# A change to a kernel

A Trainium2 kernel in raw Bass. Each change is traced through the code before it is run; then its result is given, and at the end why.

## The inputs

From the reference program:

~~~python
D_MODEL = 1024
BATCH = 1
SEQ = 512
DEPTH = 1
CHUNK = 64
Q_BLOCK = 128
SB_HEADS = 8
SB_HD = 64
SB_DIM = SB_HEADS * SB_HD
ML_HEADS = 4
ML_HD = 128
ML_DIM = ML_HEADS * ML_HD
CONV_W = 4
MEM_LEN = 256
MEM_HEADS = 4
MEM_HD = 128
MEM_DIM = MEM_HEADS * MEM_HD
N_BRANCH = 3
N_KEYS = 128
N_EXPERTS = N_KEYS * N_KEYS
PEER_HEADS = 8
PEER_QDIM = 256
PEER_HALF = PEER_QDIM // 2
PEER_TOPK = 16
PEER_BLOCK = 128
EPS = 1e-6
IN_COLS = 3 * SB_DIM + 3 * ML_DIM + 2 * ML_HEADS + ML_DIM + MEM_DIM + N_BRANCH * D_MODEL
kernel_name = "hybrid_stickbreak_mlstm_memxattn_peer"
_drawn_inputs = setup_inputs
def setup_inputs(seed: int = 0) -> dict:
    key = jax.random.key(seed)
    ks = jax.random.split(key, 26)
    def nrm(k, shape, scale):
        return jax.random.normal(k, shape, jnp.float32) * scale
    L = DEPTH
    return {
        "x": nrm(ks[0], (BATCH, SEQ, D_MODEL), 1.0),
        "mem": nrm(ks[1], (BATCH, MEM_LEN, D_MODEL), 1.0),
        "g_mix": 1.0 + nrm(ks[2], (L, D_MODEL), 0.1),
        "w_in": nrm(ks[3], (L, D_MODEL, IN_COLS), D_MODEL ** -0.5),
        "b_igate": nrm(ks[4], (L, ML_HEADS), 0.1),
        "b_fgate": 3.0 + nrm(ks[5], (L, ML_HEADS), 0.5),
        "conv_w": nrm(ks[6], (L, CONV_W, 2 * ML_DIM), 0.5),
        "conv_b": nrm(ks[7], (L, 2 * ML_DIM), 0.02),
        "ml_norm_g": 1.0 + nrm(ks[8], (L, ML_HD), 0.1),
        "mem_norm_g": 1.0 + nrm(ks[9], (L, D_MODEL), 0.1),
        "w_mem_kv": nrm(ks[10], (L, D_MODEL, 2 * MEM_DIM), D_MODEL ** -0.5),
        "q_norm_g": 1.0 + nrm(ks[11], (L, MEM_HD), 0.1),
        "k_norm_g": 1.0 + nrm(ks[12], (L, MEM_HD), 0.1),
        "w_sb_o": nrm(ks[13], (L, SB_DIM, D_MODEL), SB_DIM ** -0.5),
        "w_ml_o": nrm(ks[14], (L, ML_DIM, D_MODEL), ML_DIM ** -0.5),
        "w_mem_o": nrm(ks[15], (L, MEM_DIM, D_MODEL), MEM_DIM ** -0.5),
        "b_gate": nrm(ks[16], (L, N_BRANCH * D_MODEL), 0.1),
        "w_out": nrm(ks[17], (L, D_MODEL, D_MODEL), D_MODEL ** -0.5),
        "g_ffn": 1.0 + nrm(ks[18], (L, D_MODEL), 0.1),
        "w_peer_q": nrm(ks[19], (L, D_MODEL, PEER_HEADS * PEER_QDIM), D_MODEL ** -0.5),
        "peer_k1": nrm(ks[20], (L, PEER_HEADS, N_KEYS, PEER_HALF), PEER_HALF ** -0.5),
        "peer_k2": nrm(ks[21], (L, PEER_HEADS, N_KEYS, PEER_HALF), PEER_HALF ** -0.5),
        "peer_u": nrm(ks[22], (L, N_EXPERTS, D_MODEL), D_MODEL ** -0.5),
        "peer_v": nrm(ks[23], (L, N_EXPERTS, D_MODEL), 0.5),
    }
def setup_inputs(seed=0):
    import zlib
    import numpy as np
    out = dict(_drawn_inputs(seed))
    spreads = {}
    factors = {'b_igate': 64.0, 'conv_b': 3.348, 'q_norm_g': 3.16, 'k_norm_g': 3.259}
    for name, (base, spread) in spreads.items():
        noise = np.random.default_rng([zlib.crc32(name.encode()), seed]).standard_normal(out[name].shape)
        drawn = base * np.exp(spread * noise) if base else spread * noise
        out[name] = __import__('jax').numpy.asarray(drawn.astype(out[name].dtype))
    for name, factor in factors.items():
        out[name] = (out[name] * factor).astype(out[name].dtype)
    return out
~~~

## The kernel

This version passes the check below. Parts that the changes do not touch are left out, as marked.

~~~python
from contextlib import ExitStack
import concourse.bass as bass
import numpy as np
from concourse import mybir
F32 = mybir.dt.float32
F32R = mybir.dt.float32r
BF16 = mybir.dt.bfloat16
U32 = mybir.dt.uint32
ALU = mybir.AluOpType
ACT = mybir.ActivationFunctionType
AX = mybir.AxisListType
P = 128
T = 512
TT = T // P
D = 1024
# ... lines 16 to 21 left out
HD = 128
BANK = 512
# ... lines 24 to 44 left out
SPREAD = 128.0
KEEP = 1.0 - 1.0 / SPREAD
I_T, I_IF, I_N, I_KV, I_G, I_BR, I_OUT, I_PQ = 4, 20, 21, 37, 41, 65, 77, 85
# ... lines 48 to 60 left out
def weights_of(n):
    if n in K_AT:
        return 34 + K_AT.index(n)
    if n < I_IF:
        return (T_AT.index(n) + 8) % NT
    if n == I_IF:
        return n - I_T
    if n < I_KV:
        return n - I_T + 1
    if n in V_AT:
        return 38 + V_AT.index(n)
    return 42 + (n - I_KV - 1) // 2 if n < I_G + GATES_IN_KV else n + 1
# ... lines 73 to 78 left out
C_MIX, C_MEM, C_FFN, C_BGATE, C_CONVW, C_CONVB, C_MLG, C_QG, C_KG, NCOLS = 0, 8, 16, 24, 48, 80, 88, 89, 90, 91
# ... lines 80 to 83 left out
def build(nc, A, out, gates_dram, pre_dram, acts_dram):
    ctx = ExitStack()
    with ctx:
        def sb(name, cols, dt=F32, rows=P):
            return ctx.enter_context(nc.sbuf_tensor(name, [rows, cols], dt))
        def sem(name):
            return ctx.enter_context(nc.semaphore(name))
# ... lines 91 to 119 left out
        w_r = carve_r("w_r", 18432, 4096)
# ... lines 121 to 198 left out
        raw3 = w_raw.rearrange("p (s c) -> p s c", c=D)
        wr4 = w_r.rearrange("p (s w c) -> p s w c", s=2, w=2)
# ... lines 201 to 230 left out
        r_abs, r_f, r_lf, r_b, r_a, r_max, r_m, r_zero = (row(n) for n in range(8))
        r_all3 = r_all.rearrange("p (h t) -> p h t", t=T)
        S_X, S_Q, S_K, S_ML, S_H = 0, 6, 22, 30, 46
# ... lines 234 to 265 left out
        ps = ctx.enter_context(nc.psum_tensor("ps", [P, 8 * BANK], F32))
        def bank(b, n=1):
            return ps[:, b * BANK:(b + n) * BANK]
# ... lines 269 to 279 left out
        def slot_of(n):
            if isinstance(n, int) and 2 <= n < 4:
                return wy4[:, n - 2]
            return wx4[:, n - I_PQ] if isinstance(n, int) and I_PQ <= n < I_PQ + 2 else wr4[:, n % 2]
# ... lines 284 to 292 left out
        squared, rooted = sem("squared"), sem("rooted")
        turned, xT_hi, xT_out, memT_hi, memT_out = (
            sem("turned"), sem("xT_hi"), sem("xT_out"), sem("memT_hi"), sem("memT_out"))
        act_step, dve_step = sem("act_step"), sem("dve_step")
        w_in = [sem(f"w_in{s}") for s in range(4)]
# ... lines 298 to 303 stand in the diff
        pre_out, sig_done, br_used, gated = sem("pre_out"), sem("sig_done"), sem("br_used"), sem("gated")
# ... lines 305 to 314 stand in the diff
        suffix_done, a_ready, y_done, y_out = sem("suffix_done"), sem("a_ready"), sem("y_done"), sem("y_out")
        ml_split_hi, ml_split_lo = sem("ml_split_hi"), sem("ml_split_lo")
# ... lines 317 to 324 stand in the diff
            sem("mpT_out"), sem("my_done"), sem("my_out"))
        h_rooted, h_normed, hT_done, hT_hi, hT_out = (
# ... lines 327 to 343 left out
        def wait_low_w(eng, n, made_by_dve=1):
            if isinstance(n, int):
                made_by_dve = sum(d < n for d in DVE_LOW)
            if isinstance(n, int) and n in DVE_LOW:
                eng.wait_ge(w_lo_dve, made_by_dve + 1)
            elif not isinstance(n, int) or n >= 0:
                eng.wait_ge(w_lo_ready, n + (1 - made_by_dve))
        def wait_low_u(eng, n):
            if isinstance(n, int) and n < N_TOP:
# ... lines 353 to 357 left out
        def _(pool):
# ... lines 359 to 362 left out
            pool.memset(ml_v4[:, :, :, HD:HD + 1], 1.0).then_inc(const_set, 1)
# ... lines 364 to 379 left out
            def low_ws(base, count):
                def four(o, m):
                    for q in range(m):
                        n = base + q
                        pool.wait_ge(w_hi_ready, o * 4 + n)
# ... lines 385 to 392 left out
            def low_one(n):
                pool.tensor_tensor(slot_of(n)[:, 1, :], raw3[:, n % 4, :], slot_of(n)[:, 0, :].bitcast(F32),
# ... lines 395 to 401 left out
            for n in range(2, 6):
                pool.wait_ge(w_hi_ready, n)
# ... lines 404 to 413 left out
            low_ws(I_G + 18, I_PQ - 1 - I_G - 18)
            for n in range(I_PQ, I_PQ + 4):
                if n == I_PQ + 2:
# ... lines 417 to 421 left out
                pool.wait_ge(w_hi_ready, n)
                if n >= I_PQ + 2:
                    pool.wait_ge(item_done, n - 3)
                s_ = slot_of(n)
                pool.tensor_tensor(s_[:, 1, :], raw3[:, n % 4, :], s_[:, 0, :].bitcast(F32),
                                   ALU.subtract).then_inc(w_lo_ready, 1)
            low_ws(I_PQ + 4, ITEMS - I_PQ - 4)
# ... lines 429 to 436 left out
        def _(sp):
            def load_x(i):
                sp.dma_start(xs3[:, i, :], A["x"][i * P:(i + 1) * P, :]).then_inc(x_in[i], 16)
            def load_item(n, s, skip=0, made_by_dve=1):
                wait_low_w(sp, n - 4, made_by_dve)
                w = weights_of(n) if isinstance(n, int) else n + skip
                sp.dma_start(raw3[:, s, :], A["w"][w]).then_inc(w_in[s], 16)
# ... lines 444 to 450 stand in the diff
            load_item(2, 2)
            load_item(3, 3)
            for i in range(MT):
                sp.dma_start(mems3[:, i, :], A["mem"][i * P:(i + 1) * P, :]).then_inc(mem_in[i], 16)
            sp.dma_start(bif[:, :], A["bif"]).then_inc(if_in, 16)
            sp.dma_start(wf_raw.rearrange("p (k c) -> p k c", c=MLH),
                         A["w"][weights_of(I_IF) + 1].rearrange("p (k c) -> p k c", c=P)[:, :, 0:MLH]).then_inc(if_in, 16)
            load_item(4, 0)
            load_item(5, 1)
# ... lines 460 to 463 left out
            for n in range(6, I_IF + 8):
                load_item(n, n % 4)
            with sp.Fori((I_IF + 8) // 4, (I_KV - 1) // 4) as i:
                for s in range(4):
                    load_item(i * 4 + s, s, 1 - I_T, 3)
            sp.wait_ge(rows_made, 1)
            sp.dma_start(acts_dram[0, 0:4, :], r_max).then_inc(row_out, 16)
            loaded = I_KV - 1
            for m in range(24):
                while loaded <= gate_at(m) + 4:
                    load_item(loaded, loaded % 4)
# ... lines 475 to 479 left out
                if m == 20:
                    sp.wait_ge(s_ready, MLH)
                    sp.dma_start(xa3, A["x"].rearrange("(t p) d -> p t d", p=P)).then_inc(xa_in, 16)
# ... lines 483 to 493 left out
            for p in range(4, 12):
                load_item(I_BR + p, (I_BR + p) % 4)
# ... lines 496 to 504 left out
            sp.dma_start(keysT3, A["keysT"]).then_inc(keys_in, 16)
            load_items(I_PQ + 4, ITEMS, len(DVE_LOW))
            def load_u(n, s):
                if not isinstance(n, int) or n >= 4:
                    wait_low_u(sp, n - 4)
                sp.dma_start(u_raw[s], A["u"][n]).then_inc(u_in[s], 16)
            def load_v(n, s):
                at_least(sp, v_lo, n - 3)
                sp.dma_start(vr[:, s, :], A["v"][n]).then_inc(v_in[s], 16)
# ... lines 514 to 587 left out
            for h in range(2):
                c_ = slice(h * BANK, (h + 1) * BANK)
                sp.wait_ge(flushed, TT + h)
                sp.dma_start(out[(TT - 1) * P:TT * P, c_], h3[:, TT - 1, c_]).then_inc(stored, 16)
            sp.wait_ge(stored, 16 * (TT + 1))
        @block.tensor
        def _(pe):
            def turn(dst, src, rows_=P):
                return pe.transpose(dst, src, ident[0:rows_, 0:rows_])
# ... lines 597 to 603 stand in the diff
                                    start=k + w == 0, stop=k == KD - 1 and w == 1)
                ins.then_inc((hi_used, item_done)[w], 1)
            def t_item(n, s, b, act, made_by_dve=1):
                high_ready(n)
# ... lines 608 to 610 left out
            def n_item(n, s, j, b0, act, tiles, made=(None, None)):
                for w in range(2):
                    if w:
                        take_item(n)
                    else:
                        high_ready(n)
                    if made[w] is not None:
                        pe.wait_ge(made[w], j + 1)
                    for k in range(2):
                        for t in range(tiles):
                            ins = pe.matmul(bank(b0 + t), act[:, w, 2 * j + k, t * P:(t + 1) * P],
                                            wr4[:, s, w, k * BANK:(k + 1) * BANK],
# ... lines 623 to 637 left out
            def first_part(j, w, k, side):
                return pe.matmul(bank(t_bank(j))[:, side * 256:side * 256 + 256], wr4[:, j, w, k * P:(k + 1) * P],
# ... lines 640 to 648 left out
            def key_item(q):
                n = K_AT[q]
                for w in range(2):
                    if w:
                        take_item(n)
                    else:
                        high_ready(n)
                    pe.wait_ge((memT_hi, memT_out)[w], 2 * q + 2)
                    for k in range(2):
                        for t in range(MT):
                            ins = pe.matmul(bank(6 + t), mr4[:, w, 2 * q + k, t * P:(t + 1) * P],
                                            wr4[:, n % 2, w, k * BANK:(k + 1) * BANK], start=q + k + w == 0,
                                            stop=q == 3 and k + w == 2, skip_group_check=True)
# ... lines 662 to 681 stand in the diff
            for k in range(KD):
                pe.wait_ge(xT_hi, KD + k + 1)
# ... lines 684 to 734 left out
                n_item(V_AT[j], V_AT[j] % 2, j, 4, mr4, MT)
                gate_item(j)
# ... lines 737 to 743 stand in the diff
                        at = (i * TT + t) * 4
                        ins = turn(bank(6)[:, at:at + 4], r[:, t * P:(t + 1) * P], 4)
                ins.then_inc(cols_turned, 1)
            def causal(s, kt, q0=None):
                q0 = kt if q0 is None else q0
                at = s * 3 * BANK + CAUSAL_AT[kt] + (q0 - kt) * P
# ... lines 750 to 753 left out
            def half(h):
                return slice(SBD * h, SBD * h + SBD)
# ... lines 756 to 797 left out
            pe.wait_ge(cols_out, 1)
# ... lines 799 to 824 left out
            pe.wait_ge(qk_normed, 2)
# ... lines 826 to 847 left out
            def turn_ml():
                pe.wait_ge(ml_normed, 2)
                for h in range(MLH):
# ... lines 851 to 853 left out
                    ins.then_inc(mlT_done, 1)
# ... lines 855 to 874 left out
            def branch(b):
                pe.wait_ge(y_hi, b + 1)
                for i in range(4):
                    n, b0 = I_BR + i, 2 * i
                    if isinstance(b, int) and b == 0:
                        pe.wait_ge(*((mlT_out, 2), (mlT_out, MLH), (mpT_out, NH), (my_out, NH))[i])
# ... lines 881 to 1072 left out
        def _(act):
# ... lines 1074 to 1089 left out
            def high_w(n, q, back=2):
                act.wait_ge(w_in[q], (n // 4 + 1) * 16 if isinstance(n, int) else n * 4 + (16 - 4 * q))
                at_least(act, hi_used, n + 1 - back)
                if n >= back:
                    wait_low_w(act, n - back)
                act.activation(slot_of(n)[:, 0, :], raw3[:, q, :], ACT.Copy, scale=KEEP).then_inc(w_hi_ready, 1)
            def high_x(k, side):
                act.wait_ge(turned, side * KD + k // 2 * 2 + 2)
                act.activation(side_of(xr4[:, 0], k, side), x_part(k, side), ACT.Copy,
                               scale=cols[:, C_MIX + k:C_MIX + k + 1]).then_inc(xT_hi, 1)
# ... lines 1100 to 1102 left out
            act.wait_ge(w_in[1], 16)
            act.activation(wr4[:, 1, 0, :], raw3[:, 1, :], ACT.Copy, scale=KEEP).then_inc(w_one_hi, 1)
# ... lines 1105 to 1107 left out
            high_w(2, 2, back=4)
            square_x(2)
            square_x(3)
            act.wait_ge(squared, 1)
            act.activation(roots[:, 0:TT], sums[:, 0:TT], ACT.Sqrt, bias=eps_col[:, :],
                           scale=1.0 / D).then_inc(rooted, 1)
            high_w(3, 3, back=4)
            def mem_high(k):
                act.wait_ge(turned, 2 * KD + k + 2)
                for i in (k, k + 1):
                    act.activation(mr4[:, 0, i, :], mem_part(i), ACT.Copy,
                                   scale=cols[:, C_MEM + i:C_MEM + i + 1]).then_inc(memT_hi, 1)
                for i in (k, k + 1):
                    act.wait_ge(memT_hi, i + 1)
                    act.activation(mem_scaled[:, i, :], mr4[:, 0, i, :].bitcast(F32), ACT.Copy,
                                   scale=SPREAD - 1.0).then_inc(mem_far, 1)
# ... lines 1124 to 1126 left out
            for n in (4, 5):
                high_w(n, n % 4, back=4)
            for i in range(MT):
# ... lines 1130 to 1137 stand in the diff
                act.activation(projT3[:, 8 + g, :], conv_out[:, g % 2, :], ACT.Silu).then_inc(silu_done, 1)
            for n in range(7, I_IF + 3):
                if n == I_IF:
                    act.wait_ge(if_in, 32)
                    act.wait_ge(w_in[I_IF % 4], (I_IF // 4 + 1) * 16)
                    link(act.activation(raw3[:, I_IF % 4, :].rearrange("p (k c) -> p k c", c=P)[:, :, 32:32 + MLH],
                                        wf_raw.rearrange("p (k c) -> p k c", c=MLH), ACT.Copy))
                high_w(n, n % 4)
                if n in SILU_BEHIND:
                    silu(SILU_BEHIND[n])
            act.wait_ge(if_rows, 1)
# ... lines 1149 to 1155 stand in the diff
                    if n > I_N + 2:
                        high_w(n, n % 4)
                    if (b, j) in SILU_AFTER:
# ... lines 1159 to 1167 stand in the diff
                return ps[:, s * 3 * BANK:s * 3 * BANK + CAUSAL]
            def ln_pair(p):
                act.wait_ge(z_ready, p + 1)
                link(act.activation(lk[0], region(0), ACT.Abs))
                for h in range(2):
                    if h == 1:
                        act.wait_ge(abs_ready, p + 1)
                    link(act.activation(lk[h], lk[h], ACT.Exp, scale=-1.0))
                    act.activation(lk[h], lk[h], ACT.Ln, bias=1.0).then_inc(ln_ready, 1)
# ... lines 1177 to 1179 left out
            def exp_part(h):
                act.wait_ge(suffix_done, h + 1)
                at_least(act, y_done, h // 2)
                act.activation(aw[h % 2], region(h % 2), ACT.Exp).then_inc(a_ready, 1)
            def high_ws(*ns):
                for n in ns:
                    high_w(n, n % 4)
            def split_high(h):
                act.activation(projR3[:, h, :], projT3[:, 8 + h, :], ACT.Copy, scale=1.0 / SPREAD).then_inc(ml_split_hi, 1)
                act.activation(projR3[:, 4 + h, :], projT3[:, 12 + h, :], ACT.Copy, scale=KEEP).then_inc(ml_split_hi, 1)
            act.wait_ge(silu_done, 8)
            act.preload_act_table_set("natural_log_exp_and_others")
            for p in range(PAIRS):
# ... lines 1193 to 1197 left out
                exp_part(2 * p)
                exp_part(2 * p + 1)
# ... lines 1200 to 1206 stand in the diff
                act.wait_ge(d_ready, h + 1)
                act.activation(ew[h], ew[h], ACT.Exp, scale=-1.0).then_inc(e_ready, 1)
# ... lines 1209 to 1211 left out
            act.activation(ml_o, ml_o, ACT.Sigmoid).then_inc(ml_factors, 1)
            high_ws(I_G + 20, I_G + 21, I_G + 22)
            act.wait_ge(qk_normed, 2)
            for h in range(NH):
                act.wait_ge(qkT_done, h + 1)
# ... lines 1217 to 1223 stand in the diff
            act.activation(y_r[:, 0:2048], y_sbT, ACT.Copy, scale=1.0 / SPREAD).then_inc(y_hi, 1)
            high_ws(I_G + 23)
            def mem_exp(h):
                act.wait_ge(mmax_ready, h + 1)
                at_least(act, mpT_done, h - 1)
                for t in range(TT):
                    at = (h % 2) * 2 * BANK + t * MEM
                    d = 8 + (h % 2) * 4 + t
                    ins = act.activation(probs[h % 2][:, t * MEM:(t + 1) * MEM], ps[:, at:at + MEM], ACT.Exp,
                                         bias=den[:, (h % 2) * 4 + t:(h % 2) * 4 + t + 1], accum_out=den[:, d:d + 1])
# ... lines 1234 to 1237 left out
            for h in range(NH):
# ... lines 1239 to 1244 left out
                elif h == 2:
                    for q in range(MLH):
                        act.wait_ge(mlT_done, q + 1)
                        act.activation(yT[1][:, q, :], bank(q), ACT.Copy,
                                       scale=cols[:, C_MLG:C_MLG + 1]).then_inc(mlT_out, 1)
            high_ws(I_G + 25)
            act.wait_ge(mlT_out, MLH)
            act.activation(y_r[:, 4096:6144], y_mlT, ACT.Copy, scale=1.0 / SPREAD).then_inc(y_hi, 1)
            high_w(I_BR + 2, (I_BR + 2) % 4)
            act.wait_ge(my_out, NH)
            act.wait_ge(y_lo, 1)
            act.activation(y_r[:, 8192:10240], y_memT, ACT.Copy, scale=1.0 / SPREAD).then_inc(y_hi, 1)
            def gate_of(p):
                act.wait_ge(pre_back[p % 4], p // 4 * 16 + 16)
                for e in range(2):
                    pre = gate_s3[:, p % 4, e * T:(e + 1) * T]
                    b_ = C_BGATE + 2 * p + e
                    ins = act.activation(pre, pre, ACT.Sigmoid, bias=cols[:, b_:b_ + 1])
                ins.then_inc(sig_done, 1)
            def merged_hi(q):
                act.wait_ge(br_used, 18 + 2 * q)
                act.activation(merged_r[:, q * D:(q + 1) * D], bank(2 * q, 2), ACT.Copy,
                               scale=1.0 / SPREAD).then_inc(m_hi, 1)
            for p in range(12):
                if p == 0:
                    gate_of(0)
                else:
                    high_w(I_BR + p + 2, (I_BR + p + 2) % 4)
# ... lines 1273 to 1278 left out
            def square_h(b, t):
                c_ = S_H + 4 * (1 - b) + t
                act.wait_ge(h_out, b * TT + t + 1)
                return act.activation(junk[:, 0:BANK], h3[:, t, b * BANK:(b + 1) * BANK], ACT.Square,
                                      accum_out=sums[:, c_:c_ + 1])
            link(act.activation(roots[:, 60:61], eps_col[:, :], ACT.Sqrt))
            for n in range(I_OUT + 3, I_OUT + 7):
# ... lines 1286 to 1296 stand in the diff
                link(square_h(1, t))
                act.activation(roots[:, c_], sums[:, c_], ACT.Sqrt, bias=sums[:, S_H + 8 + t:S_H + 9 + t],
                               scale=1.0 / (D * SPREAD * SPREAD)).then_inc(h_rooted, 1)
# ... lines 1300 to 1302 left out
            act.activation(hs3[:, TT - 1, BANK:D], h3[:, TT - 1, BANK:D], ACT.Copy,
                           scale=rstd[:, S_H + TT - 1:S_H + TT]).then_inc(h_scaled_act, 1)
            for k in range(KD):
                act.wait_ge(hT_done, k + 1)
                act.activation(hr4[:, 0, k, :], block_bank(k), ACT.Copy, scale=g_small[:, k:k + 1]).then_inc(hT_hi, 1)
            for n in range(I_PQ + 2, I_PQ + 4):
                high_w(n, n % 4, back=4)
# ... lines 1310 to 1313 left out
            def high_u(n, s):
                act.wait_ge(u_in[s], (n - s) * 4 + 16 if isinstance(n, int) else n * 4 + (16 - 4 * s))
                at_least(act, u_done, n - 3)
                act.activation(u2[s][:, 0, :], u_raw[s], ACT.Copy, scale=KEEP).then_inc(u_hi, 1)
            def query(n):
                act.wait_ge(item_done, I_PQ + n + 1)
                at_least(act, score_done, n - 3)
                act.activation(qryT3[:, n % 4, :], bank(query_bank(n)), ACT.Copy).then_inc(pq_out, 1)
                if 2 <= n < 14:
                    high_w(I_PQ + n + 2, (I_PQ + n + 2) % 4)
# ... lines 1324 to 1327 left out
            def gelu(n, s):
                act.wait_ge(u_done, n + 1)
                if not isinstance(n, int) or n >= 4:
                    act.wait_ge(act_stored[s], (n - s) * 4 if isinstance(n, int) else n * 4 - 4 * s)
# ... lines 1332 to 1337 left out
            def gate_exp(t):
                act.wait_ge(cand_top, t + 1)
                act.activation(lists[t % 2].gate, lists[t % 2].gate, ACT.Exp).then_inc(cand_exp, 1)
# ... lines 1341 to 1370 left out
            def prepare(n, s):
                act.wait_ge(v_in[s], (n - s) * 4 + 16 if isinstance(n, int) else n * 4 + (16 - 4 * s))
                at_least(act, down_done, n - 3)
                act.activation(v2[s][:, 0, :], vr[:, s, :], ACT.Copy, scale=KEEP).then_inc(v_hi, 1)
                act.wait_ge(w_full, n + 1)
                act.activation(w2[:, s, 0, :], wf[:, s % 2, :], ACT.Copy, scale=1.0 / SPREAD).then_inc(w_hi, 1)
# ... lines 1377 to 1390 left out
        def _(dve):
# ... lines 1392 to 1394 left out
                ins.then_inc(dve_step, 1)
                dve.wait_ge(dve_step, steps[0])
# ... lines 1397 to 1403 stand in the diff
            dve.wait_ge(params_in, 16)
            dve.tensor_scalar(qg_scaled[:, :], cols[:, C_QG:C_QG + 1], HD_SCALE, None, ALU.mult)
            dve.tensor_scalar(g_small[:, :], cols[:, C_FFN:C_FFN + KD], 1.0 / SPREAD, None, ALU.mult)
            link(dve.tensor_scalar(key_cols[:, 0:2 * KD], cols[:, C_MIX:C_MIX + 2 * KD], SPREAD, None, ALU.mult))
# ... lines 1408 to 1415 stand in the diff
                dve.wait_ge(x_far, n + 1)
                dve.wait_ge(xT_hi, n // 2 * 2 + 2)
# ... lines 1418 to 1426 left out
            dve.tensor_tensor(wr4[:, 1, 1, :], raw3[:, 1, :], wr4[:, 1, 0, :].bitcast(F32), ALU.subtract).then_inc(w_lo_dve, 1)
            for k in range(KD):
                x_low(k, 1)
            dve.wait_ge(rooted, 1)
# ... lines 1431 to 1433 left out
            def take_keys():
                dve.wait_ge(rooted, 2)
# ... lines 1436 to 1439 left out
                                      ALU.mult).then_inc(k_out, 1)
            def square_keys():
# ... lines 1442 to 1448 stand in the diff
                dve.wait_ge(proj_out, g + 1)
                at_least(dve, silu_done, g - 1)
                x_, y_ = projT3[:, 8 + g, :], conv_out[:, g % 2, :]
                w = [cols[:, C_CONVW + g * 4 + k:C_CONVW + g * 4 + k + 1] for k in range(4)]
                link(dve.tensor_scalar(y_, x_, w[3], cols[:, C_CONVB + g:C_CONVB + g + 1], ALU.mult, ALU.add))
                for k in range(3):
                    lag = 3 - k
                    ins = dve.scalar_tensor_tensor(out=y_[:, lag:T], in0=x_[:, 0:T - lag], scalar=w[k],
                                                   in1=y_[:, lag:T], op0=ALU.mult, op1=ALU.add)
# ... lines 1458 to 1477 left out
            low_w(I_IF + 1)
# ... lines 1479 to 1485 stand in the diff
            link(dve.tensor_tensor_scan(r_b, r_lf, r_zero, 0.0, ALU.add, ALU.add))
            link(dve.scalar_tensor_tensor(out=r_a, in0=r_max, scalar=bif[:, 0:1], in1=r_b,
                                          op0=ALU.add, op1=ALU.subtract))
            link(dve.tensor_tensor_scan(r_max, r_a, r_a, 0.0, ALU.max, ALU.max))
            dve.tensor_tensor(r_m, r_b, r_max, ALU.add).then_inc(rows_made, 1)
            natural = [sb_v3, None, ml_o3, mem_q3]
            for b in range(4):
                dve.wait_ge(item_done, I_N + 4 * b + 4)
                for t in range(TT):
                    src = bank(4 * (1 - b % 2) + t)
                    if b == 1:
                        ins = dve.tensor_scalar(ml_v4[:, t, :, 0:HD], src.rearrange("p (h c) -> p h c", c=HD),
# ... lines 1498 to 1511 left out
            for m in range(3):
                take_gate(m)
                low_w(I_KV + 3 + 2 * m)
                if m == 0:
# ... lines 1516 to 1522 stand in the diff
                                  ALU.mult).then_inc(n_out, 1)
            take_gate(3)
# ... lines 1525 to 1531 stand in the diff
            def norm_k():
                k_ = mem_k.rearrange("p (g c) -> p g c", c=HD)
                dve.tensor_tensor(k_, k_, spread(rstd[:, S_K:S_ML], 8, HD), ALU.mult).then_inc(qk_normed, 1)
            def region(s):
                return ps[:, s * 3 * BANK:s * 3 * BANK + CAUSAL]
            def keep(h):
                dve.wait_ge(ln_ready, h + 1)
                ins = dve.scalar_tensor_tensor(out=lk[h % 2], in0=region(h % 2), scalar=0.0, in1=lk[h % 2],
                                               op0=ALU.max, op1=ALU.add)
# ... lines 1541 to 1544 left out
                for k in (2, 1):
                    at = CAUSAL_AT[k] + P
                    own, below = lk[h % 2][:, at:at + (3 - k) * P], lk[h % 2][:, CAUSAL_AT[k + 1]:CAUSAL_AT[k + 1] + (3 - k) * P]
                    ins = dve.tensor_tensor(own, own, below, ALU.add)
# ... lines 1549 to 1557 left out
            def decay(h):
                if h == 0:
                    dve.wait_ge(row_in, 32)
                    dve.wait_ge(cols_out, 1)
# ... lines 1562 to 1567 left out
            def split_low(h):
                dve.wait_ge(ml_split_hi, 2 * h + 1)
                dve.scalar_tensor_tensor(out=projR3[:, 8 + h, :], in0=projR3[:, h, :].bitcast(F32), scalar=1.0 - SPREAD,
                                         in1=projT3[:, 8 + h, :], op0=ALU.mult, op1=ALU.add).then_inc(ml_split_lo, 1)
# ... lines 1572 to 1578 left out
            for p in range(PAIRS):
# ... lines 1580 to 1589 left out
                if p == PAIRS - 1:
                    dve.wait_ge(cols_turned, 1)
                    dve.tensor_copy(key_cols[:, :], bank(6)[:, 0:32]).then_inc(cols_out, 1)
# ... lines 1593 to 1610 left out
            def divide(h):
                dve.wait_ge(num_done, h + 1)
                base = h % 2 * 3 * BANK
                d_ = ps[:, base:base + 2 * BANK].rearrange("p (a b) -> p a b", b=BANK)[:, :, HD:2 * HD + 2:HD + 1]
# ... lines 1615 to 1619 left out
                for t in range(TT):
                    at = (h % 2 * 3 + t // 2) * BANK + (t % 2) * (HD + 1)
                    ins = dve.tensor_scalar(y_ml4[:, t, h, :], ps[:, at:at + HD], den[:, 4 + t:5 + t], None, ALU.mult)
# ... lines 1623 to 1633 left out
                    take_gate(18)
            dve.wait_ge(num_out, MLH)
# ... lines 1636 to 1642 stand in the diff
            def scale_ml(half):
                y_ = y_ml[:, half * D:(half + 1) * D].rearrange("p (g c) -> p g c", c=HD)
                dve.tensor_tensor(y_, y_, spread(rstd[:, S_ML + half * 8:S_ML + half * 8 + 8], 8, HD),
                                  ALU.mult).then_inc(ml_normed, 1)
            gate_ml()
            take_gate(21)
            dve.wait_ge(ml_factors, 2)
            link(dve.reciprocal(rstd[:, S_ML:S_H], roots[:, S_ML:S_H]))
            scale_ml(0)
            def mem_max(h):
                n4 = (h % 2) * 4
                dve.wait_ge(ms_ready, h + 1)
                dve.tensor_reduce(den[:, n4:n4 + 4], ps[:, (h % 2) * 2 * BANK:(h % 2 + 1) * 2 * BANK].rearrange(
# ... lines 1656 to 1662 left out
            def low_y(b):
                dve.wait_ge(y_hi, b + 1)
                dve.scalar_tensor_tensor(out=y_r[:, b * 4096 + 2048:(b + 1) * 4096],
                                         in0=y_r[:, b * 4096:b * 4096 + 2048].bitcast(F32), scalar=1.0 - SPREAD,
                                         in1=(y_sbT, y_mlT, y_memT)[b], op0=ALU.mult, op1=ALU.add).then_inc(y_lo, 1)
# ... lines 1668 to 1684 left out
            def gate_branch(b, i):
# ... lines 1686 to 1694 left out
                for e in range(2):
# ... lines 1696 to 1698 left out
                    dve.tensor_tensor(m_ if b == 1 else bank(g), bank(g), m_, ALU.add).then_inc(br_used, 1)
            def merged_lo(q):
                dve.wait_ge(m_hi, q + 1)
                dve.scalar_tensor_tensor(out=merged_r[:, 4096 + q * D:4096 + (q + 1) * D],
                                         in0=merged_r[:, q * D:(q + 1) * D].bitcast(F32), scalar=1.0 - SPREAD,
                                         in1=bank(2 * q, 2), op0=ALU.mult, op1=ALU.add).then_inc(m_lo, 1)
# ... lines 1705 to 1717 left out
            def add_x(b, t):
                c_ = slice(b * BANK, (b + 1) * BANK)
                dve.tensor_tensor(h3[:, t, c_], bank(4 * b + t), xa3[:, t, c_], ALU.add).then_inc(h_out, 1)
            def factor_h(t):
                c_ = slice(S_H + t, S_H + t + 1)
                dve.wait_ge(h_rooted, t + 2)
                dve.reciprocal(rstd[:, c_], roots[:, c_]).then_inc(h_factors, 1)
            def norm_h(t, b):
                half = slice(b * BANK, (b + 1) * BANK)
                dve.wait_ge(h_factors, t + 2)
                dve.tensor_scalar(hs3[:, t, half], h3[:, t, half], rstd[:, S_H + t:S_H + t + 1], None,
                                  ALU.mult).then_inc(h_normed, 1)
# ... lines 1730 to 1732 left out
            low_w(I_PQ - 1)
            dve.wait_ge(h_rooted, 1)
            dve.tensor_scalar(sums[:, S_H + 8:S_H + 12], sums[:, S_H + 4:S_H + 8], 1.0 / (D * SPREAD * SPREAD),
                              EPS / (SPREAD * SPREAD), ALU.mult, ALU.add).then_inc(h_factors, 1)
# ... lines 1737 to 1745 left out
            norm_h(0, 0)
            norm_h(0, 1)
# ... lines 1748 to 1755 stand in the diff
            norm_h(2, 1)
            norm_h(3, 0)
# ... lines 1758 to 1783 left out
            def candidates(t):
# ... lines 1785 to 1787 left out
                link(dve.tensor_tensor(cand[:, t % 2 * 2048:(t % 2 + 1) * 2048].rearrange(
                    "p (h i j) -> p h i j", i=TOPK, j=TOPK),
                                       v_[:, :, 0, :].unsqueeze(3).broadcast_to([P, PH, TOPK, TOPK]),
                                       v_[:, :, 1, :].unsqueeze(2).broadcast_to([P, PH, TOPK, TOPK]), ALU.add))
# ... lines 1792 to 1825 left out
            def take_lists(t):
                c_ = slice(t * P, (t + 1) * P)
# ... lines 1828 to 1882 left out
            def prepare_four(c, par, first=0, last=CH):
                for s in range(first, last):
# ... lines 1885 to 1896 left out
                    dve.scalar_tensor_tensor(out=w2[:, s, 1, :], in0=w2[:, s, 0, :].bitcast(F32),
                                             scalar=-KEEP * SPREAD, in1=wf[:, s % 2, :], op0=ALU.mult,
                                             op1=ALU.add).then_inc(w_lo, 1)
# ... lines 1900 to 1910 left out
            for q in range(TT - 1):
                dve.wait_ge(tile_done, q + 1)
                dve.scalar_tensor_tensor(out=h3[:, q, :], in0=bank(2 * q, 2), scalar=SPREAD, in1=h3[:, q, :],
                                         op0=ALU.mult, op1=ALU.add).then_inc(flushed, 1)
            for h in range(2):
                c_ = slice(h * BANK, (h + 1) * BANK)
                dve.wait_ge(tile_done, TT + h)
                dve.scalar_tensor_tensor(out=h3[:, TT - 1, c_], in0=bank(2 * TT - 2 + h), scalar=SPREAD,
                                         in1=h3[:, TT - 1, c_], op0=ALU.mult, op1=ALU.add).then_inc(flushed, 1)
# ... lines 1920 to 1969 left out
~~~

## The check

Each version is built for the chip and then run in the instruction-level simulator with its race detector on. The run must end, and the outputs must be finite and agree with the reference within bounds. A version can fail by a data race, a semaphore race, a deadlock, NaN or inf, wrong values, a read of memory that it has not written, or a refusal by the build. The simulator fills memory that was never written with NaN and refuses most reads of bytes that still belong to an earlier tile.

## Change 1, to the kernel above

~~~diff
--- before.py
+++ after.py
@@ -298,6 +298,7 @@
         w_hi_ready, w_lo_ready, item_done = sem("w_hi_ready"), sem("w_lo_ready"), sem("item_done")
         w_lo_dve = sem("w_lo_dve")
         w_one_hi, mem_far = sem("w_one_hi"), sem("mem_far")
+        w_half, w_half_hi = sem("w_half"), sem("w_half_hi")
         rstd_made = sem("rstd_made")
         h_scaled_act, h_factors = sem("h_scaled_act"), sem("h_factors")
         proj_out, n_out, pq_out, h_out, out_tile = sem("proj_out"), sem("n_out"), sem("pq_out"), sem("h_out"), sem("out_tile")
@@ -305,10 +306,9 @@
         pre_stored = [sem(f"pre_stored{s}") for s in range(2)]
         pre_back = [sem(f"pre_back{s}") for s in range(4)]
         y_hi, y_lo, m_hi, m_lo = sem("y_hi"), sem("y_lo"), sem("m_hi"), sem("m_lo")
-        if_ln = sem("if_ln")
-        rows_made, thr_made, cols_turned, cols_out = sem("rows_made"), sem("thr_made"), sem("cols_turned"), sem("cols_out")
+        rows_made, if_made, cols_turned, cols_out = sem("rows_made"), sem("if_made"), sem("cols_turned"), sem("cols_out")
         conv_done, silu_done, x_far = sem("conv_done"), sem("silu_done"), sem("x_far")
-        qk_squared, qk_rooted, qk_normed = sem("qk_squared"), sem("qk_rooted"), sem("qk_normed")
+        qk_normed = sem("qk_normed")
         z_ready, ln_ready, keep_ready = sem("z_ready"), sem("ln_ready"), sem("keep_ready")
         sb_consts, keep_hi, keep_lo = sem("sb_consts"), sem("keep_hi"), sem("keep_lo")
         abs_ready = sem("abs_ready")
@@ -317,8 +317,8 @@
         s_ready, d_ready, e_ready, e_masked, w_ready, num_done, num_out = (
             sem("s_ready"), sem("d_ready"), sem("e_ready"), sem("e_masked"), sem("w_ready"), sem("num_done"),
             sem("num_out"))
-        ml_squared, ml_factors, ml_normed, mlT_done, mlT_out = (
-            sem("ml_squared"), sem("ml_factors"), sem("ml_normed"), sem("mlT_done"), sem("mlT_out"))
+        ml_factors, ml_normed, mlT_done, mlT_out = (
+            sem("ml_factors"), sem("ml_normed"), sem("mlT_done"), sem("mlT_out"))
         qkT_done, qkT_out = sem("qkT_done"), sem("qkT_out")
         ms_ready, mmax_ready, mexp_ready, mp_ready, mpT_done, mpT_out, my_done, my_out = (
             sem("ms_ready"), sem("mmax_ready"), sem("mexp_ready"), sem("mp_ready"), sem("mpT_done"),
@@ -444,7 +444,9 @@
             load_x(0)
             sp.dma_start(cols[:, :], A["cols"]).then_inc(params_in, 16)
             load_x(1)
-            load_item(0, 0)
+            for i in range(2):
+                c_ = slice(i * BANK, (i + 1) * BANK)
+                sp.dma_start(raw3[:, 0, c_], A["w"][weights_of(0)][:, c_]).then_inc((w_half, w_in[0])[i], 16)
             load_item(1, 1)
             load_x(2)
             load_x(3)
@@ -597,7 +599,7 @@
             def take_item(n, made_by_dve=1):
                 wait_low_w(pe, n, made_by_dve)
             def high_ready(n):
-                pe.wait_ge(w_hi_ready, n)
+                pe.wait_ge(w_hi_ready, n + 1 if isinstance(n, int) and n == I_PQ - 1 else n)
             def t_part(s, b, act, w):
                 for k in range(KD):
                     ins = pe.matmul(bank(b), slot_of(s)[:, w, k * P:(k + 1) * P], act[:, w, k, :],
@@ -662,20 +664,22 @@
                     ins.then_inc((hi_used, item_done)[w], 1)
             for i in range(2):
                 turn_tile(i, range(KD))
-            high_ready(1)
+            pe.wait_ge(w_half_hi, 1)
             for k in range(KD):
+                if k == 4:
+                    high_ready(1)
                 pe.wait_ge(xT_hi, k + 1)
                 first_part(0, 0, k, 0)
             take_item(0)
             for k in range(KD):
                 if k in (2, 4):
                     turn_tile(1 + k // 2, range(4))
-                if k == 4:
+                if k == 1:
                     pe.wait_ge(w_one_hi, 1)
                 pe.wait_ge(xT_out, k + 1)
                 first_part(0, 1, k, 0)
-                if k >= 4:
-                    for q in (2 * k - 8, 2 * k - 7):
+                if 1 <= k < 5:
+                    for q in (2 * k - 2, 2 * k - 1):
                         first_part(1, 0, q, 0)
             for i in range(2, 4):
                 turn_tile(i, range(4, KD))
@@ -737,7 +741,7 @@
             pe.wait_ge(n_out, 4 * TT + MT)
             pe.wait_ge(sb_consts, 5)
             def turn_rows():
-                pe.wait_ge(thr_made, 1)
+                pe.wait_ge(if_made, 2)
                 pe.wait_ge(y_out, PAIRS - 1)
                 for i, r in enumerate((r_a, r_m)):
                     for t in range(TT):
@@ -1130,8 +1134,8 @@
                 square_mem(i)
             act.activation(roots[:, TT:S_Q], sums[:, TT:S_Q], ACT.Sqrt, bias=eps_col[:, :],
                            scale=1.0 / D).then_inc(rooted, 1)
+            high_w(6, 2)
             mem_high(4)
-            high_w(6, 2)
             mem_high(6)
             def silu(g):
                 act.wait_ge(conv_done, g + 1)
@@ -1149,7 +1153,7 @@
             link(act.activation(r_abs, r_zero, ACT.Abs, bias=bif[:, 1:2]))
             link(act.activation(r_abs, r_abs, ACT.Exp, scale=-1.0))
             high_w(I_N + 2, (I_N + 2) % 4)
-            act.activation(r_abs, r_abs, ACT.Ln, bias=1.0).then_inc(if_ln, 1)
+            act.activation(r_abs, r_abs, ACT.Ln, bias=1.0).then_inc(if_made, 1)
             for b in range(4):
                 for j in range(4):
                     n = I_N + 4 * b + j + 2
@@ -1159,9 +1163,9 @@
                         silu(SILU_AFTER[b, j])
             for n in range(I_KV + 2, I_G + GATES_IN_KV):
                 high_w(n, n % 4)
-            act.wait_ge(qk_squared, 2)
+            act.wait_ge(squared, 3)
             act.activation(roots[:, S_Q:S_ML], sums[:, S_Q:S_ML], ACT.Sqrt, bias=eps_col[:, :],
-                           scale=1.0 / HD).then_inc(qk_rooted, 1)
+                           scale=1.0 / HD).then_inc(rooted, 1)
             high_w(I_G + 4, (I_G + 4) % 4)
             high_w(I_G + 5, (I_G + 5) % 4)
             def region(s):
@@ -1200,7 +1204,7 @@
                 high_ws(n + 2)
                 if p == 0:
                     act.wait_ge(rows_made, 1)
-                    act.activation(r_m, r_m, ACT.Exp, scale=-1.0).then_inc(thr_made, 1)
+                    act.activation(r_m, r_m, ACT.Exp, scale=-1.0).then_inc(if_made, 1)
                 if p < PAIRS - 1:
                     split_high(p)
             for h in range(MLH):
@@ -1217,7 +1221,7 @@
                 act.activation(mem_qT3[:, h, :], bank(h), ACT.Copy, scale=qg_scaled[:, 0:1]).then_inc(qkT_out, 1)
             act.wait_ge(qkT_done, NH + 1)
             act.activation(mem_kT, bank(4, 2), ACT.Copy, scale=cols[:, C_KG:C_KG + 1]).then_inc(qkT_out, 1)
-            act.wait_ge(ml_squared, 1)
+            act.wait_ge(squared, 4)
             act.activation(roots[:, S_ML:S_H], sums[:, S_ML:S_H], ACT.Sqrt, bias=eps_col[:, :],
                            scale=1.0 / HD).then_inc(ml_factors, 1)
             act.wait_ge(y_out, PAIRS)
@@ -1286,11 +1290,11 @@
                 high_w(n, n % 4)
             for t in range(2):
                 link(square_h(0, t))
+            high_w(I_PQ, I_PQ % 4, back=4)
             high_ws(I_PQ - 1)
+            high_w(I_PQ + 1, (I_PQ + 1) % 4, back=5)
             link(square_h(0, 2))
             square_h(0, 3).then_inc(h_rooted, 1)
-            for n in range(I_PQ, I_PQ + 2):
-                high_w(n, n % 4, back=n + 4 - I_PQ)
             act.wait_ge(h_factors, 1)
             def root_h(t):
                 c_ = slice(S_H + t, S_H + t + 1)
@@ -1397,7 +1401,7 @@
             dve.wait_ge(const_made, 4)
             dve.tensor_tensor(rest_r, neg_ones[:, :], neg_tri[:, :], ALU.subtract).then_inc(sb_consts, 1)
             def low_w(n):
-                dve.wait_ge(w_hi_ready, max(n, 1))
+                dve.wait_ge(w_hi_ready, n + 1 if n == I_PQ - 1 else max(n, 1))
                 at_least(dve, item_done, n - 1)
                 dve.tensor_tensor(wr4[:, n % 2, 1, :], raw3[:, n % 4, :], wr4[:, n % 2, 0, :].bitcast(F32),
                                   ALU.subtract).then_inc(w_lo_dve, 1)
@@ -1408,8 +1412,10 @@
             dve.wait_ge(x_in[0], 16)
             dve.scalar_tensor_tensor(out=sb_v[:, 0:D], in0=xs3[:, 0, :], scalar=1.0, in1=xs3[:, 0, :],
                                      op0=ALU.mult, op1=ALU.mult, accum_out=sums[:, 0:1]).then_inc(squared, 1)
-            dve.wait_ge(w_in[0], 16)
-            dve.tensor_scalar(wr4[:, 0, 0, :], raw3[:, 0, :], KEEP, None, ALU.mult).then_inc(w_hi_ready, 1)
+            for i in range(2):
+                c_ = slice(i * BANK, (i + 1) * BANK)
+                dve.wait_ge((w_half, w_in[0])[i], 16)
+                dve.tensor_scalar(wr4[:, 0, 0, c_], raw3[:, 0, c_], KEEP, None, ALU.mult).then_inc((w_half_hi, w_hi_ready)[i], 1)
             low_w(0)
             def x_low(k, side):
                 n = side * KD + k
@@ -1442,7 +1448,7 @@
                 dve.wait_ge(k_out, MT)
                 link(dve.tensor_tensor(qk_squares[:, 2048:3072], mem_k, mem_k, ALU.mult))
                 dve.tensor_reduce(sums[:, S_K:S_ML], qk_squares[:, 2048:3072].rearrange("p (g c) -> p g c", c=HD), AX.X,
-                                  ALU.add).then_inc(qk_squared, 1)
+                                  ALU.add).then_inc(squared, 1)
             dve.wait_ge(row_in, 16)
             link(dve.tensor_copy(rstd_b.rearrange("q (t p) -> q t p", p=P), rstd_p.rearrange("q (p t) -> q t p", p=P)))
             def conv(g):
@@ -1479,7 +1485,7 @@
             dve.wait_ge(item_done, I_N)
             dve.tensor_tensor(r_zero, bank(0)[32:32 + MLH, :], rstd_b[32:32 + MLH, :], ALU.mult).then_inc(if_rows, 1)
             dve.tensor_tensor(r_max, bank(0)[0:MLH, :], rstd_b[0:MLH, :], ALU.mult).then_inc(if_rows, 1)
-            dve.wait_ge(if_ln, 1)
+            dve.wait_ge(if_made, 1)
             link(dve.tensor_scalar(r_f, r_zero, bif[:, 1:2], 0.0, ALU.add, ALU.min))
             dve.memset(r_zero, 0.0)
             link(dve.tensor_tensor(r_lf, r_f, r_abs, ALU.subtract))
@@ -1516,7 +1522,7 @@
                     dve.wait_ge(n_out, 4 * TT)
                     link(dve.tensor_tensor(qk_squares[:, 0:2048], mem_q, mem_q, ALU.mult))
                     dve.tensor_reduce(sums[:, S_Q:S_K], qk_squares[:, 0:2048].rearrange("p (g c) -> p g c", c=HD), AX.X,
-                                      ALU.add).then_inc(qk_squared, 1)
+                                      ALU.add).then_inc(squared, 1)
             dve.wait_ge(item_done, V_AT[3] + 1)
             for t in range(MT):
                 dve.tensor_scalar(mem_v3[:, t, :], bank(4 + t), rstd[:, TT + t:TT + t + 1], None,
@@ -1525,7 +1531,7 @@
             def spread(col, n, m):
                 return col.unsqueeze(2).broadcast_to([P, n, m])
             def norm_q():
-                dve.wait_ge(qk_rooted, 1)
+                dve.wait_ge(rooted, 3)
                 link(dve.reciprocal(rstd[:, S_Q:S_ML], roots[:, S_Q:S_ML]))
                 q_ = mem_q.rearrange("p (g c) -> p g c", c=HD)
                 dve.tensor_tensor(q_, q_, spread(rstd[:, S_Q:S_K], 16, HD), ALU.mult).then_inc(qk_normed, 1)
@@ -1636,7 +1642,7 @@
             link(dve.tensor_tensor(squares, y_ml, y_ml, ALU.mult))
             take_gate(20)
             dve.tensor_reduce(sums[:, S_ML:S_H], squares.rearrange("p (g c) -> p g c", c=HD), AX.X,
-                              ALU.add).then_inc(ml_squared, 1)
+                              ALU.add).then_inc(squared, 1)
             def gate_ml():
                 dve.wait_ge(ml_factors, 1)
                 link(dve.scalar_tensor_tensor(out=y_ml, in0=y_ml, scalar=SPREAD, in1=ml_o, op0=ALU.mult, op1=ALU.mult))
@@ -1748,8 +1754,8 @@
             add_last(2)
             factor_h(1)
             norm_h(1, 0)
+            norm_h(1, 1)
             add_last(3)
-            norm_h(1, 1)
             factor_h(2)
             norm_h(2, 0)
             factor_h(3)
~~~

### Trace

1. Hunks in order.
   - New semaphores `w_half`, `w_half_hi`. `if_ln` and `thr_made` become `if_made`. `qk_squared` and `ml_squared` join `squared`; `qk_rooted` joins `rooted`.
   - SP loads item 0 into `raw3[:, 0]` as two 512-column halves.
   - `high_ready` waits `n + 1` for item `I_PQ - 1` = 84.
   - PE start: `first_part(0,0,k)` begins on the first half; `first_part(1,0,q)` moves from k=4..7 to k=1..4, and the `w_one_hi` wait to k=1.
   - `turn_rows` waits `if_made` 2.
   - ACT: `high_w(6, 2)` goes before `mem_high(4)`; Ln/Exp and root signals are renamed; items 84, 85, 86 are issued as 85, 84, 86, ahead of `square_h(0, 2)`.
   - DVE: `low_w(84)` waits 85; item 0 is converted in halves; waits are renamed; `norm_h(1, 1)` goes before `add_last(3)`.

2. Halved load. The destinations are columns 0..511 and 512..1023 of slot 0, with `w_half` +16 and `w_in[0]` +16. Each semaphore has one DMA in flight for item 0. DVE waits for 16 on each before reading its half, so neither count can be filled by the other transfer. The next user of slot 0 is `load_item(4, 0)`, which goes through `wait_low_w(sp, 0)`. `low_w(0)` follows both DVE conversions, and thus both DMA waits, on a strict FIFO engine. Item 4 then needs `w_in[0]` at (4//4+1)*16 = 32: one 16 from item 0, one from item 4. The count still fits.

3. Is the same-engine read in `low_w(0)` covered for the first half? It reads all of `wr4[:, 0, 0, :]` after waiting `w_hi_ready` >= 1. That increment sits on the second conversion, behind the first in the DVE queue. The Trainium skill warns that DRAIN alone does not order a read after a write, and that a semaphore does; completion of the later FIFO instruction also covers the earlier. The fp32 operands are SBUF with a scalar immediate, legal as before.

4. PE first loop. k=0..3 reads weight columns 0..511, exactly the converted half, after `w_half_hi` 1. At k=4 `high_ready(1)` gives `w_hi_ready` >= 1 before column 512. Could ACT's `high_w(2, ...)` supply that 1 before DVE does? Lines 1105 to 1107 are left out; the old PE wait and `low_w(0)` used the same threshold against the same two increments, and the change only places PE's wait four matmuls later. No new increment joins this semaphore.

5. PE second loop. k=1 gives q=0,1; k=2 gives 2,3; k=4 gives 6,7; eight parts as before. `xT_hi` had already reached 8 in the first loop, and `w_one_hi` is waited for before q=0. Does `t_bank(1)` overlap a transpose bank still being read? `t_bank` and `x_part` are not printed. Side 0 holds 8 parts of 256 columns, or 4 banks; items 0 and 1 take 2; the side-1 parts for k<4 take 2: exactly 8. This fits `turn_tile(.., range(4))` running early and `range(4, KD)` later, so a dedicated bank is likely though not shown.

6. Can the earlier `w_one_hi` wait deadlock? PE now holds `turn_tile(2)` and `turn_tile(3)` behind it. ACT needs `w_in[1]` and whatever stands in lines 1100 to 1102, left out. `square_x(2)` and `square_x(3)` come after it on ACT. `xT_out` >= 2 needs side-0 x and item 0 only. No printed line makes ACT need side 1 first.

7. `high_w(6, 2)` before `mem_high(4)`. It needs `w_in[2]` >= 32, `hi_used` >= 5, and item 4's low part. Does PE reach item 4's high part only after `memT_hi` 5 or 6? The PE and DVE lines (684 to 734, 1458 to 1477) are left out. In the old order `high_w(6)` preceded `mem_high(6)`, so PE's item 4 did not depend on parts 6 and 7; a dependence on 4 and 5 alone is possible but unprinted. This remains a residual hang risk.

8. `if_made`: ACT's Ln makes 1, ACT's Exp makes 2. Exp waits `rows_made`, which DVE raises after its own `if_made` 1 wait. PE waits for 2. All increments come from one FIFO engine, so no threshold has two possible sources.

9. `squared`: DVE x0 makes 1 and ACT waits 1. Keys make 2 and queries make 3, and ACT waits 3 before the root over `S_Q:S_ML`. The y_ml reduce makes 4. Might 2 arrive before ACT's wait for 1? `square_keys` needs `k_out`, whose `take_keys` needs `rooted` 2, later than that wait. `rooted`: ACT makes 1, 2, 3 and DVE waits 1, 2, 3. The old qk wait for 2 maps to 3, and the old `ml_squared` 1 to 4. The arithmetic agrees.

10. Items 85, 84, 86. Item n's count is n because item 1 uses `w_one_hi`. Now 84 means item 85 is done, 85 means both, 86 all three. Consumers: DVE `low_w(84)` waits 85; Pool `low_ws(59, 25)` ends at 83, whose count 83 precedes the swap; Pool for 85 waits 85 and for 86 waits 86. PE for 85 waits 86. All thresholds imply their own item.

11. Buffers for the swap. Item 85 goes to `wx4[:, 0]` and 86 to `wx4[:, 1]`; 84 goes to `wr4[:, 0]`. Guards: 85 needs `hi_used` >= 82; 84 needs 83; 86 with back=5 needs 82, unchanged from before. What did `square_h(0, 2)` and `(0, 3)` order beforehand? Of other engines' signals, only `h_out` 3 and 4. DVE then reads banks 2, 3 and `xa3`, and `xa3` is still used for b=1, so it cannot be the memory of `wx4`. `hi_used` 82 also implies every branch item is finished. The carve itself is not printed.

12. Cycle through 85? Its load waits for low 81, made by Pool from `w_hi_ready` 81. 86's load waits for low 82. PE items 81 to 84 write banks 4 to 7, and 81 to 83 need no ACT square. `low_w(84)` needs ACT past `square_h(0, 1)`, i.e. `h_out` 2, from adds for item 80. No loop appears in the printed lines.

13. `norm_h(1, 1)` waits `h_factors` 3: 1 from the sums, 2 and 3 from `factor_h(0)` and `(1)`. The order of `h_normed` increments is unchanged. `add_last(3)` is only delayed; ACT's `square_h(1, 3)` waits for it, and nothing in `norm_h(1, 1)` waits on that square.

14. Five semaphores go (`if_ln`, `thr_made`, `qk_squared`, `qk_rooted`, `ml_squared`) and three come, so the budget is not strained. No fault follows from the printed lines. The riskiest new access is DVE's read of item 84 after reordered increments, closed by `n + 1 if n == I_PQ - 1`. Hidden order around `high_w(6, 2)` and the bank of `first_part(1, ...)` are what could still hang or race. The forecast is a pass.

Verdict before the run: it passes the check (chance of passing: 83 in 100).

### Result

The version passed the check. It also gave the right result on a Trainium2 chip.

## Why change 1 passed

A near version failed with a data race:

~~~text
RaceCondition: Single-core race (core 0)
READ(w_r) without proper synchronization with prior op WRITE(w_r) which is Activation instruction #256, but this READ is only synchronized with Activation instructions through #255.
Prior Instruction I-7767 : ACT Activation wait:S[w_lo_ready]>=76 out=[dt.float32r@w_r_set:[[4096, 128], [1, 1024]]] in=[dt.float32@w_raw_set:[[4096, 128], [1, 1024]], 0, 0.9921875, 0] func=ActivationFunctionType.Copy  update:S[w_hi_ready]++1
[cut]
~~~

From that version to this one:

~~~diff
--- before.py
+++ after.py
@@ -600,5 +600,5 @@
                 wait_low_w(pe, n, made_by_dve)
             def high_ready(n):
-                pe.wait_ge(w_hi_ready, n)
+                pe.wait_ge(w_hi_ready, n + 1 if isinstance(n, int) and n == I_PQ - 1 else n)
             def t_part(s, b, act, w):
                 for k in range(KD):
@@ -1402,5 +1402,5 @@
             dve.tensor_tensor(rest_r, neg_ones[:, :], neg_tri[:, :], ALU.subtract).then_inc(sb_consts, 1)
             def low_w(n):
-                dve.wait_ge(w_hi_ready, max(n, 1))
+                dve.wait_ge(w_hi_ready, n + 1 if n == I_PQ - 1 else max(n, 1))
                 at_least(dve, item_done, n - 1)
                 dve.tensor_tensor(wr4[:, n % 2, 1, :], raw3[:, n % 4, :], wr4[:, n % 2, 0, :].bitcast(F32),
~~~

The easiest place to break was `w_hi_ready`, a bare count. Item 1 signals `w_one_hi` instead, so item n normally brings the count to n. The change issues `high_w(I_PQ, ...)` before `high_ws(I_PQ - 1)`: item 85 now makes 84 and item 84 makes 85. A wait for 84 therefore proves only that item 85 is written.

One consumer of item 84's high part must wait for 85. It is DVE, through `n + 1 if n == I_PQ - 1 else max(n, 1)`. The near version has the plain waits.

Its message reports a read of `w_r` synchronised with Activation only through #255, while the writer is #256. That write is a `Copy` at scale 0.9921875 into `w_r_set`, incrementing `w_hi_ready`. Item 84 goes to `wr4`, while item 85 goes to `wx4`, so #256 is likely item 84 and #255 item 85. The reader is not named; it is likely DVE's `low_w(84)`. The near version on a chip: not run.

The deciding rule comes from the code's counting and the message: a count orders a read only behind the increments it includes and what those follow. Pool waits 85 and 86 for items 85 and 86, by when both are made.

The trace in hindsight. The forecast was right. Step 10 decided it: recounted, the order 85, 84, 86 gives counts 84, 85, 86, and step 14 names the same `n + 1` line. Several rested on left-out lines. Step 4 left open what stops `high_w(2, ...)` from supplying the first `w_hi_ready`; step 5 counted banks without `t_bank` or `x_part`; step 7 left open a hang around `high_w(6, 2)`; steps 11 and 12 relied on an unprinted carve, and on Pool making item 81's low part although `DVE_LOW` is not printed. The simulator pass finds no race or hang there in the simulator, and the chip run gave the right result, though one right run does not prove that an ordering always holds.

To carry over. When writes that share one counting semaphore are reordered, recompute which item each count now proves, and check the threshold of every consumer of the swapped items on every engine.
